# A change to a kernel

A Trainium2 kernel in Tile. Each change is traced through the code before it is run; then its result is given, and at the end why.

## The inputs

From the reference program:

~~~python
D_MODEL = 2048
BATCH = 1
SEQ = 256
DEPTH = 2
HEAD_DIM = 64
MIX_WIDTH = D_MODEL
A_WIDTH = MIX_WIDTH // 2
A_HEADS = A_WIDTH // HEAD_DIM
A_KV_HEADS = A_HEADS // 4
WINDOW = 128
B_WIDTH = MIX_WIDTH - A_WIDTH
POOL_WINDOWS = (2, 4, 8, 16)
POOL_GROUPS = len(POOL_WINDOWS)
POOL_GW = B_WIDTH // POOL_GROUPS
C_WIDTH = MIX_WIDTH // 2
C_HEADS = 4
C_DV = C_WIDTH // C_HEADS
C_DQK = C_DV // 2
C_CONV = 4
C_CHUNK = 64
FORGET_BIAS = 3.0
D_WIDTH = MIX_WIDTH - C_WIDTH
D_HEADS = D_WIDTH // HEAD_DIM
D_KV_HEADS = D_HEADS // 4
MOBA_BLOCK = 256
MOBA_TOPK = 3
MOBA_QCHUNK = 32
D_FF = 5632
FFN_CONV = 3
NORM_EPS = 1e-6
NEG_INF = -1e30
EVEN_IN = A_WIDTH + 2 * A_KV_HEADS * HEAD_DIM + B_WIDTH
ODD_IN = 2 * C_HEADS * C_DQK + 2 * C_WIDTH + 2 * C_HEADS + D_WIDTH + 2 * D_KV_HEADS * HEAD_DIM
N_EVEN = (DEPTH + 1) // 2
N_ODD = DEPTH // 2
kernel_name = 'hybrid_swa_pool_mlstm_moba_block'
_drawn_inputs = setup_inputs
def setup_inputs(seed: int = 0) -> dict:
    key = jax.random.key(seed)
    ks = jax.random.split(key, 25)
    D = D_MODEL
    def nrm(k, shape, s):
        return s * jax.random.normal(k, shape, jnp.float32)
    def gain(k, shape):
        return 1.0 + nrm(k, shape, 0.05)
    return {
        'x': nrm(ks[0], (BATCH, SEQ, D), 1.0),
        'c': nrm(ks[1], (BATCH, D), 1.0),
        'ada_w': nrm(ks[2], (DEPTH, D, 6 * D), D ** -0.5),
        'ada_b': nrm(ks[3], (DEPTH, 6 * D), 0.02),
        'norm_mix_pre': gain(ks[4], (DEPTH, D)),
        'norm_mix_post': gain(ks[5], (DEPTH, D)),
        'norm_ffn_pre': gain(ks[6], (DEPTH, D)),
        'norm_ffn_post': gain(ks[7], (DEPTH, D)),
        'ffn_w_up': nrm(ks[8], (DEPTH, D, 2 * D_FF), D ** -0.5),
        'ffn_conv_w': nrm(ks[9], (DEPTH, FFN_CONV, D_FF), FFN_CONV ** -0.5),
        'ffn_conv_b': nrm(ks[10], (DEPTH, D_FF), 0.02),
        'ffn_w_down': nrm(ks[11], (DEPTH, D_FF, D), D_FF ** -0.5),
        'ev_w_in': nrm(ks[12], (N_EVEN, D, EVEN_IN), D ** -0.5),
        'ev_w_out': nrm(ks[13], (N_EVEN, MIX_WIDTH, D), MIX_WIDTH ** -0.5),
        'ev_sinks': nrm(ks[14], (N_EVEN, A_HEADS), 1.0),
        'ev_pool_w': nrm(ks[15], (N_EVEN, POOL_GROUPS, POOL_GW, POOL_GW), POOL_GW ** -0.5),
        'ev_pool_b': nrm(ks[16], (N_EVEN, POOL_GROUPS, POOL_GW), 0.02),
        'ev_pool_scale': gain(ks[17], (N_EVEN, B_WIDTH)),
        'od_w_in': nrm(ks[18], (N_ODD, D, ODD_IN), D ** -0.5),
        'od_w_out': nrm(ks[19], (N_ODD, MIX_WIDTH, D), MIX_WIDTH ** -0.5),
        'od_conv_w': nrm(ks[20], (N_ODD, C_CONV, 2 * C_HEADS * C_DQK), C_CONV ** -0.5),
        'od_conv_b': nrm(ks[21], (N_ODD, 2 * C_HEADS * C_DQK), 0.02),
        'od_gate_b': jnp.concatenate([nrm(ks[22], (N_ODD, C_HEADS), 0.1),
                                      FORGET_BIAS + nrm(ks[23], (N_ODD, C_HEADS), 0.1)], axis=-1),
        'od_mh_norm': gain(ks[24], (N_ODD, C_WIDTH)),
    }
def setup_inputs(seed=0):
    import zlib
    import numpy as np
    out = dict(_drawn_inputs(seed))
    spreads = {}
    factors = {'ffn_conv_b': 6.084, 'ev_pool_b': 5.836, 'od_conv_b': 8.0, 'od_mh_norm': 13.896}
    for name, (base, spread) in spreads.items():
        noise = np.random.default_rng([zlib.crc32(name.encode()), seed]).standard_normal(out[name].shape)
        drawn = base * np.exp(spread * noise) if base else spread * noise
        out[name] = __import__('jax').numpy.asarray(drawn.astype(out[name].dtype))
    for name, factor in factors.items():
        out[name] = (out[name] * factor).astype(out[name].dtype)
    return out
~~~

## The kernel

This version passes the check below.

~~~python
from contextlib import ExitStack
import numpy as np
import concourse.bass as bass
import concourse.tile as tile
from concourse import mybir
from concourse._compat import with_exitstack
F32 = mybir.dt.float32
F32R = mybir.dt.float32r
AF = mybir.ActivationFunctionType
OP = mybir.AluOpType
AX = mybir.AxisListType
PSUM = bass.MemoryType.PSUM
D = 2048
T = 256
NK = D // 128
FF = 5632
NF = FF // 128
EPS = 1e-6
FAR = -2.6e32
FF_CHUNKS = ((0, 16), (16, 16), (32, 12))
N0 = 12
SH_M, SC_M, GT_M, SH_F, SC_F, GT_F = range(6)
DVE_ADA = ([(0, GT_M, b) for b in range(NK)] + [(0, s, b) for b in range(8, NK) for s in (SC_F, SH_F)]
           + [(0, GT_F, b) for b in range(NK)]
           + [(1, s, b) for s in (SC_M, SH_M, GT_M, SC_F, SH_F, GT_F) for b in range(NK)])
PAIRS = [(8 * t + j, 8 * t + 4 + j) for t in range(2) for j in range(4)]
HEADS = np.array([64 * h + e for pr in PAIRS for h in pr for e in range(64)])
def cols(v):
    return v.reshape(-1, 128).T
def w_tiles(w):
    k, m = w.shape
    return w.reshape(k // 128, 128, m // 128, 128).transpose(2, 1, 0, 3)
def w_halves(w):
    k, m = w.shape
    return w.reshape(2, 8, 128, m // 256, 256).transpose(3, 0, 2, 1, 4).reshape(-1, 128, 8, 256)
def w_quarters(w):
    k, m = w.shape
    w = w.reshape(4, 4, 128, m // 512, 4, 128).transpose(0, 3, 2, 4, 1, 5)
    return w.reshape(4, m // 512, 128, 16, 128)
def w_moving(w):
    k, m = w.shape
    return w.reshape(k // 512, 4, 128, m // 512, 512).transpose(3, 0, 2, 1, 4)
def ada_quarters(sc, sh):
    w = np.stack([sc.reshape(D, 4, 4, 4, 32), sh.reshape(D, 4, 4, 4, 32)], axis=4)
    w = w.transpose(1, 0, 3, 4, 2, 5).reshape(4, 8, 2, 128, 1024)
    return w.transpose(0, 1, 3, 2, 4)
class Smalls:
    def __init__(self):
        self.at, self.n = {}, 0
    def add(self, name, n):
        self.at[name] = (self.n, n)
        self.n += n
SM = Smalls()
for l in range(2):
    SM.add(f"ada_b{l}", 96)
    for nm in ("norm_mix_pre", "norm_mix_post", "norm_ffn_pre", "norm_ffn_post"):
        SM.add(f"{nm}{l}", NK)
    SM.add(f"ffn_w{l}", 3 * NF)
    SM.add(f"ffn_b{l}", NF)
SM.add("pool_b", 8)
SM.add("pool_scale", 8)
SM.add("sinks", 16)
SM.add("od_w", 32)
SM.add("od_b", 8)
SM.add("mh", 8)
SM.add("gate_b", 2)
def lay_out(i):
    f = lambda n: np.asarray(i[n])
    a = {}
    a["x"] = f("x")[0]
    c = f("c")[0]
    a["c_col"] = cols(c)
    a["c_row"] = c[None]
    aw = f("ada_w")
    sec = lambda l, s: aw[l][:, s * D:(s + 1) * D]
    a["ada_m"] = ada_quarters(sec(0, SC_M), sec(0, SH_M))
    a["ada_f"] = ada_quarters(sec(0, SC_F), sec(0, SH_F))
    a["ada_dve"] = np.stack([sec(l, s)[:, 128 * b:128 * b + 128].T for l, s, b in DVE_ADA])
    ev = f("ev_w_in")[0]
    a["ev_first"] = w_quarters(np.concatenate([ev[:, 1024:1280], ev[:, :1024][:, HEADS], ev[:, 1536:1792]], axis=1))
    a["ev_v"] = w_halves(ev[:, 1280:1536])
    a["ev_p"] = w_tiles(ev[:, 1792:])
    wo = f("ev_w_out")[0]
    a["ev_out"] = w_moving(np.concatenate([wo[:1024][HEADS], wo[1024:]]))
    a["pool_w"] = f("ev_pool_w")[0].reshape(4, 2, 128, 256).transpose(2, 0, 1, 3)
    od = f("od_w_in")[0]
    a["od_qk"] = w_tiles(od[:, :1024])
    a["od_v"] = w_halves(od[:, 1024:2048])
    a["od_o"] = w_tiles(od[:, 2048:3072])
    g = od[:, 3072:3080]
    z = np.zeros((D, 28), g.dtype)
    a["od_g"] = np.concatenate([g[:, :4], z, g[:, 4:]], axis=1).reshape(NK, 128, 36).transpose(1, 0, 2)
    a["od_q"] = w_tiles(od[:, 3080:4104][:, HEADS])
    a["od_k"] = w_tiles(od[:, 4104:4360])
    a["od_vd"] = w_halves(od[:, 4360:4616])
    wo = f("od_w_out")[0]
    a["od_out"] = w_moving(np.concatenate([wo[1024:][HEADS], wo[:1024]]))
    up, dn = f("ffn_w_up"), f("ffn_w_down")
    a["up"] = np.stack([w_tiles(up[l]) for l in range(2)])
    a["down"] = np.stack([w_moving(dn[l]) for l in range(2)])
    sm = np.zeros((128, SM.n), np.float32)
    def put(name, v):
        o, n = SM.at[name]
        sm[:, o:o + n] = v
    for l in range(2):
        put(f"ada_b{l}", cols(f("ada_b")[l]))
        for nm in ("norm_mix_pre", "norm_mix_post", "norm_ffn_pre", "norm_ffn_post"):
            put(f"{nm}{l}", cols(f(nm)[l]))
        put(f"ffn_w{l}", np.concatenate([cols(f("ffn_conv_w")[l][j]) for j in range(3)], axis=1))
        put(f"ffn_b{l}", cols(f("ffn_conv_b")[l]))
    put("pool_b", cols(f("ev_pool_b")[0].reshape(-1)))
    put("pool_scale", cols(f("ev_pool_scale")[0]))
    put("sinks", np.broadcast_to(f("ev_sinks")[0], (128, 16)))
    put("od_w", np.concatenate([cols(f("od_conv_w")[0][j]) for j in range(4)], axis=1))
    put("od_b", cols(f("od_conv_b")[0]))
    put("mh", cols(f("od_mh_norm")[0]))
    gb = np.zeros((128, 2), np.float32)
    gb[0:4, 0] = f("od_gate_b")[0][:4]
    gb[0:4, 1] = f("od_gate_b")[0][4:]
    put("gate_b", gb)
    a["smalls"] = sm
    return {k: np.ascontiguousarray(v) for k, v in a.items()}
@with_exitstack
def trunk(ctx: ExitStack, tc: tile.TileContext, A, out):
    nc = tc.nc
    const = ctx.enter_context(tc.tile_pool(name="const", bufs=1))
    wst = ctx.enter_context(tc.tile_pool(name="wst", bufs=4))
    whp = ctx.enter_context(tc.tile_pool(name="whp", bufs=6))
    wlp = ctx.enter_context(tc.tile_pool(name="wlp", bufs=5))
    gr = ctx.enter_context(tc.tile_pool(name="gr", bufs=41))
    sml = ctx.enter_context(tc.tile_pool(name="sml", bufs=4))
    pp = ctx.enter_context(tc.tile_pool(name="pp", bufs=8, space=PSUM))
    ALL = slice(None)
    def granule(dt=F32, shape=(128, 2, T)):
        return gr.tile(list(shape), dt, name="g", tag="g")
    def half(name, dt=F32):
        return sml.tile([128, T], dt, name=name, tag="t", bufs=4)
    def bank(shape):
        return pp.tile(list(shape), F32, name="ps", tag="ps")
    smalls = const.tile([128, SM.n], F32, name="smalls")
    c_col = const.tile([128, NK], F32, name="c_col")
    c_rep = const.tile([128, NK, 32], F32, name="c_rep")
    c_row = const.tile([128, D], F32, name="c_row")
    X = [const.tile([128, D], F32, name=f"x{t}") for t in range(2)]
    nc.sync.dma_start(c_col, A["c_col"])
    nc.scalar.activation(c_col, c_col, AF.Silu)
    nc.vector.tensor_copy(c_rep, c_col[:, :, None].to_broadcast([128, NK, 32]))
    def x_part(t, c):
        return X[t][:, 512 * c:512 * c + 512]
    def sm(name, j=None, n=1):
        o, w = SM.at[name]
        return smalls[:, o:o + w] if j is None else smalls[:, o + j:o + j + n]
    ones = const.tile([128, 128], F32, name="ones")
    nc.vector.memset(ones, 1.0)
    ones_r = const.tile([128, 128], F32R, name="ones_r")
    nc.vector.tensor_copy(ones_r, ones)
    ident = const.tile([128, 128], F32, name="ident")
    nc.gpsimd.affine_select(ident, ones, pattern=[[-1, 128]], compare_op=OP.is_equal, fill=0.0,
                            base=0, channel_multiplier=1)
    eps = const.tile([128, 1], F32, name="eps")
    nc.vector.memset(eps, EPS)
    dist = const.tile([128, 384], F32, name="dist")
    def distances(windowed):
        for q0, cs in ((0, slice(0, 128)), (128, slice(128, 384))):
            n = cs.stop - cs.start
            d = dist[:, cs]
            nc.gpsimd.iota(d, pattern=[[1, n]], base=-q0, channel_multiplier=-1, allow_small_or_imprecise_dtypes=True)
            nc.gpsimd.affine_select(d, d, pattern=[[-1, n]], compare_op=OP.is_ge, fill=FAR,
                                    base=q0, channel_multiplier=1)
            if windowed and q0:
                nc.gpsimd.affine_select(d, d, pattern=[[1, n]], compare_op=OP.is_gt, fill=FAR,
                                        base=128 - q0, channel_multiplier=-1)
        return dist
    after = const.tile([128, T], F32, name="after")
    nc.gpsimd.memset(after, 0.0)
    nc.gpsimd.affine_select(after, after, pattern=[[1, T]], compare_op=OP.is_ge, fill=-1e32,
                            base=0, channel_multiplier=-1)
    class Behind:
        gen, pace, due, fillers = iter(()), 0.0, 0.0, []
        def step(self):
            self.due += self.pace
            while self.due >= 1:
                self.due -= 1
                next(self.gen, None)
            for f in list(self.fillers):
                if next(f, 1) == 1:
                    self.fillers.remove(f)
        def fill(self, f):
            self.fillers.append(f)
            return f
        def drain(self, *fs):
            for f in fs:
                for _ in f:
                    pass
                if f in self.fillers:
                    self.fillers.remove(f)
        def finish(self):
            for _ in self.gen:
                pass
    behind = Behind()
    def load(src, shape=(128, NK, 128)):
        w = wst.tile(list(shape), F32, name="w", tag="w")
        nc.sync.dma_start(w, src)
        return w
    def split(src, hi, lo):
        nc.scalar.activation(hi, src, AF.Copy)
        nc.vector.tensor_tensor(lo, src, hi.bitcast(F32), op=OP.subtract)
    def load_split(src, shape=(128, NK, 128)):
        w = load(src, shape)
        n = shape[1]
        parts = []
        for i in range(2):
            a, b = (n // 2) * i, n if i else n // 2
            hi = whp.tile([128, b - a, shape[2]], F32R, name="whi", tag="whi")
            lo = wlp.tile([128, b - a, shape[2]], F32R, name="wlo", tag="wlo")
            split(w[:, a:b, :], hi, lo)
            parts.append((hi, lo))
        behind.step()
        def at(i):
            hi, lo = parts[i // (n // 2) if i < n else 1]
            i %= n // 2
            return hi[:, i, :], lo[:, i, :]
        return at
    def mm3(ps, lhs, rhs, first, last, **kw):
        (lh, ll), (rh, rl) = lhs, rhs
        nc.tensor.matmul(ps, lh, rh, start=first, stop=False, **kw)
        nc.tensor.matmul(ps, lh, rl, start=False, stop=False, **kw)
        nc.tensor.matmul(ps, ll, rh, start=False, stop=last, **kw)
    def products(srcs, act, nk=NK):
        W = [load_split(s, (128, nk, 128)) for s in srcs]
        PS = [bank((128, T)) for _ in srcs]
        for k in range(nk):
            for w, ps in zip(W, PS):
                mm3(ps, w(k), act(k), k == 0, k == nk - 1)
        return PS
    def product(src, act):
        return products([src], act)[0]
    def tok(a, t):
        return tuple(p[:, 128 * t:128 * t + 128] for p in a)
    def product_tok(srcs, act, dst):
        ps = [bank((128, 256)) for _ in range(2)]
        for h, src in enumerate(srcs):
            w = load_split(src, (128, 8, 256))
            for k in range(8):
                for t in range(2):
                    mm3(ps[t], tok(act(8 * h + k), t), w(k), h + k == 0, h == 1 and k == 7)
        for t in range(2):
            nc.scalar.activation(dst[:, t, :], ps[t], AF.Copy)
    mod = {(l, s): const.tile([128, NK], F32, name=f"mod{l}{s}") for l in range(2) for s in range(6)}
    ada_b = lambda l, s: sm(f"ada_b{l}", s * NK, NK)
    def ada_pair(name, q, sc, sh):
        ps = bank((128, 8, 32))
        for k2 in range(8):
            w = load(A[name][q, k2], (128, 2, 1024))
            for r in range(2):
                k = 2 * k2 + r
                for j in range(4):
                    nc.tensor.matmul(ps[32 * j:32 * j + 32], c_rep[:, k, :], w[:, r, 256 * j:256 * j + 256],
                                     start=k == 0, stop=k == NK - 1, tile_position=(0, 32 * j))
            if k2 < 7:
                yield
        tr = sml.tile([128, 8, 32], F32, name="tr", tag="t", bufs=4)
        nc.vector.transpose(tr.rearrange("p a b -> p (a b)"), ps.rearrange("p a b -> p (a b)"))
        c = slice(4 * q, 4 * q + 4)
        for s, a in ((sc, 0), (sh, 4)):
            nc.vector.tensor_tensor(mod[0, s][:, c], tr[:, a:a + 4, 0], ada_b(0, s)[:, c], op=OP.add)
        yield
    def ada_rows(n0, n1):
        for n in range(n0, n1):
            l, s, b = DVE_ADA[n]
            m = mod[l, s][:, b:b + 1]
            w = load(A["ada_dve"][n], (128, 1, D))[:, 0, :]
            nc.vector.scalar_tensor_tensor(w, w, 1.0, c_row, op0=OP.mult, op1=OP.mult, accum_out=m)
            nc.vector.tensor_tensor(m, m, ada_b(l, s)[:, b:b + 1], op=OP.add)
            yield
    def rstd2(ss):
        st = sml.tile([128, 2, 2], F32, name="r2", tag="r2", bufs=3)
        m, r = st[:, 0, :], st[:, 1, :]
        nc.vector.tensor_reduce(m, ss, axis=AX.X, op=OP.add)
        nc.scalar.activation(m, m, AF.Sqrt, bias=eps, scale=1.0 / D)
        nc.vector.reciprocal(r, m)
        return r
    def sums():
        return sml.tile([128, 2, 4], F32, name="ss", tag="ss", bufs=4)
    def square_sum(src, acc):
        nc.scalar.activation(granule(shape=(128, 512)), src, AF.Square, accum_out=acc)
    class Norm:
        def __init__(self, ss, l, sc, sh, gain):
            r = rstd2(ss)
            self.diag = []
            for t in range(2):
                d = sml.tile([128, 128], F32, name="diag", tag="diag", bufs=2)
                nc.vector.tensor_scalar(d, ident, r[:, t:t + 1], None, op0=OP.mult)
                self.diag.append(d)
            self.s = sml.tile([128, NK], F32, name="s", tag="s", bufs=2)
            self.sc, self.b, self.gain = mod[l, sc], mod[l, sh], sm(gain)
            self.H = {}
        def scale(self, c):
            nc.vector.scalar_tensor_tensor(self.s[:, c], self.sc[:, c], 1.0, self.gain[:, c], op0=OP.add, op1=OP.mult)
        def tile(self, k):
            if k not in self.H:
                ps = bank((128, T))
                for t in range(2):
                    nc.tensor.matmul(ps[:, 128 * t:128 * t + 128], X[t][:, 128 * k:128 * k + 128], self.diag[t],
                                     start=True, stop=True)
                h = half("h")
                nc.scalar.activation(h, ps, AF.Identity, scale=self.s[:, k:k + 1], bias=self.b[:, k:k + 1])
                g = granule(F32R)
                nc.vector.tensor_copy(g[:, 0, :], h)
                nc.vector.tensor_tensor(g[:, 1, :], h, g[:, 0, :].bitcast(F32), op=OP.subtract)
                self.H[k] = g[:, 0, :], g[:, 1, :]
            return self.H[k]
    def preload_sqrt(src):
        d = sml.tile([128, 1], F32, name="d", tag="d", bufs=1)
        nc.scalar.activation(d, src, AF.Sqrt)
    class Post:
        def __init__(self, l, gt, gain):
            self.l, self.gt, self.gain = l, gt, gain
            self.Y = {}
            self.ss = sums()
        def gates(self):
            a = sml.tile([128, NK], F32, name="a", tag="a", bufs=1)
            ar = sml.tile([128, 2, NK], F32R, name="ar", tag="ar", bufs=1)
            nc.vector.tensor_tensor(a, mod[self.l, self.gt], sm(self.gain), op=OP.mult)
            nc.vector.tensor_copy(ar[:, 0, :], a)
            nc.vector.tensor_tensor(ar[:, 1, :], a, ar[:, 0, :].bitcast(F32), op=OP.subtract)
            def diagonals(q):
                dg = []
                for e in range(2):
                    dg.append(granule(F32R, (128, 4, 128)))
                    nc.vector.tensor_tensor(dg[e], ident[:, None, :].to_broadcast([128, 4, 128]),
                                            ar[:, e, 4 * q:4 * q + 4].bitcast(F32)[:, :, None].to_broadcast([128, 4, 128]),
                                            op=OP.mult)
                return dg
            dg = diagonals(0)
            yield
            self.row = []
            for q in range(4):
                ps = bank((128, 512))
                for e in range(2):
                    nc.tensor.matmul(ps, ones_r, dg[e].rearrange("p a b -> p (a b)"), start=e == 0, stop=e == 1)
                if q < 3:
                    dg = diagonals(q + 1)
                self.row.append(granule(shape=(128, 512)))
                nc.scalar.activation(self.row[q], ps, AF.Copy)
                yield
        def take(self, c, PS, first, last):
            for t in range(2):
                ps = PS[t]
                if first:
                    self.Y[c, t] = granule(shape=(128, 512))
                y = self.Y[c, t]
                if first and last:
                    square_sum(ps, self.ss[:, t, c:c + 1])
                    nc.vector.tensor_tensor(y, ps, self.row[c], op=OP.mult)
                elif first:
                    nc.scalar.activation(y, ps, AF.Copy)
                else:
                    nc.vector.tensor_tensor(y, ps, y, op=OP.add)
                    if last:
                        square_sum(y, self.ss[:, t, c:c + 1])
                        nc.vector.tensor_tensor(y, y, self.row[c], op=OP.mult)
        def finish(self, each):
            r = rstd2(self.ss)
            for c in range(4):
                for t in range(2):
                    x = x_part(t, c)
                    nc.vector.scalar_tensor_tensor(x, self.Y[c, t], r[:, t:t + 1], x, op0=OP.mult, op1=OP.add)
                    each(t, c, x)
        def finish_norm(self, *norm):
            ss = sums()
            self.finish(lambda t, c, x: square_sum(x, ss[:, t, c:c + 1]))
            n = Norm(ss, *norm)
            n.scale(ALL)
            return n.tile
    def product_rows(srcs, acts, post, c, first, last):
        if last and c == 0:
            post.filler = behind.fill(post.gates())
        ps = [bank((128, 512)) for _ in range(2)]
        n = len(acts)
        for q, src in enumerate(srcs):
            w = load_split(src, (128, 4, 512))
            for k in range(4):
                a = acts[4 * q + k]
                for t in range(2):
                    mm3(ps[t], tok(a, t), w(k), q + k == 0, 4 * q + k == n - 1)
        if last and c == 3:
            behind.drain(post.filler)
        post.take(c, ps, first, last)
        if last and c == 1:
            preload_sqrt(post.ss[:, 0, 0:1])
    def key_halves(PS):
        kz = []
        for ps in PS:
            g = granule()
            nc.gpsimd.memset(g, 0.0)
            for e in range(2):
                nc.scalar.activation(g[64 * e:64 * e + 64, e, :], ps[64 * e:64 * e + 64, :], AF.Copy)
                kz.append(g[:, e, :])
        return kz
    def scores(q, kz, mask, h, sink):
        ps = bank((128, 384))
        nc.tensor.matmul(ps[:, 0:128], q[:, 0:128], kz[:, 0:128], start=True, stop=True)
        nc.tensor.matmul(ps[:, 128:384], q[:, 128:256], kz, start=True, stop=True)
        p = sml.tile([128, 384], F32, name="p", tag="p", bufs=6)
        nc.vector.scalar_tensor_tensor(p, mask, 2.0 ** (-(h + 1) / 2), ps, op0=OP.mult, op1=OP.add)
        st = sml.tile([128, 8], F32, name="st", tag="st", bufs=4)
        nm, den, es, rc = (st[:, 2 * i:2 * i + 2] for i in range(4))
        seg = (slice(0, 128), slice(128, 384))
        for i in range(2):
            nc.vector.reduce_max(nm[:, i:i + 1], p[:, seg[i]], axis=AX.X)
        if sink is None:
            nc.vector.tensor_scalar(nm, nm, -1.0, None, op0=OP.mult)
        else:
            nc.vector.tensor_scalar(nm, nm, sink, -1.0, op0=OP.max, op1=OP.mult)
            nc.scalar.activation(es, nm, AF.Exp, bias=sink)
        for i in range(2):
            nc.scalar.activation(p[:, seg[i]], p[:, seg[i]], AF.Exp, bias=nm[:, i:i + 1],
                                 accum_out=den[:, i:i + 1])
        if sink is not None:
            nc.vector.tensor_tensor(den, den, es, op=OP.add)
        nc.vector.reciprocal(rc, den)
        for i in range(2):
            nc.vector.tensor_scalar(p[:, seg[i]], p[:, seg[i]], rc[:, i:i + 1], None, op0=OP.mult)
        return p
    def attention(Q, kz, v, mask, sinks, mix):
        P = None
        for t in range(len(PAIRS) + 1):
            while len(Q) <= min(t, len(PAIRS) - 1):
                yield
            PT = []
            if t:
                for p in P:
                    ps = bank((128, 384))
                    for i in range(3):
                        nc.tensor.transpose(ps[:, 128 * i:128 * i + 128], p[:, 128 * i:128 * i + 128], ident)
                    PT.append(sml.tile([128, 384], F32, name="pt", tag="p", bufs=6))
                    nc.scalar.activation(PT[-1], ps, AF.Copy)
            if t < len(PAIRS):
                P = [scores(Q[t], kz[h // 4], mask, h, None if sinks is None else sinks(h)) for h in PAIRS[t]]
            if t:
                po = bank((128, T))
                for e, h in enumerate(PAIRS[t - 1]):
                    o = po[64 * e:64 * e + 64]
                    vs = lambda i: v[:, i, 64 * (h // 4):64 * (h // 4) + 64]
                    nc.tensor.matmul(o, vs(0), PT[e][:, 0:256], start=True, stop=False, tile_position=(0, 64 * e))
                    nc.tensor.matmul(o[:, 128:256], vs(1), PT[e][:, 256:384], start=False, stop=True,
                                     tile_position=(0, 64 * e))
                split(po, *mix(t - 1))
            yield
    class Copies:
        def __init__(self):
            self.g, self.e = None, 1
        def new(self):
            self.e ^= 1
            if self.e == 0:
                self.g = granule()
            return self.g[:, self.e, :]
        def copy(self, ps, **kw):
            d = self.new()
            nc.scalar.activation(d, ps, AF.Copy, **kw)
            return d
    def new_mix():
        M = {}
        def mix(k):
            if k not in M:
                g = granule(F32R)
                M[k] = g[:, 0, :], g[:, 1, :]
            return M[k]
        return mix
    def tiles(name):
        a = A[name]
        return [a[i] for i in range(a.shape[0])]
    def project_out(name, mix, post):
        for c in range(4):
            product_rows([A[name][c, q] for q in range(4)], [mix(k) for k in range(NK)], post, c, True, True)
        return post
    def pool_consts():
        t = const.tile([128, 16], F32, name="pos")
        nc.gpsimd.iota(t, pattern=[[1, 16]], base=1, channel_multiplier=0, allow_small_or_imprecise_dtypes=True)
        r = const.tile([128, 4, 16], F32, name="rec")
        for g in range(4):
            nc.vector.tensor_scalar(r[:, g, :], t, float(2 << g), None, op0=OP.min)
        nc.vector.reciprocal(r, r)
        return r
    def pool_tile(g, ps, rec):
        pd = sml.tile([128, 16 + T], F32, name="pd", tag="p", bufs=6)
        nc.gpsimd.memset(pd[:, 0:16], 0.0)
        nc.scalar.activation(pd[:, 16:], ps, AF.Copy)
        s = pd
        for i in range(g + 1):
            n, lag = (2 << i) - 1, 1 << i
            z = sml.tile([128, 16 + T], F32, name="pz", tag="p", bufs=6)
            nc.gpsimd.tensor_tensor(z[:, n:], s[:, n:], s[:, n - lag:16 + T - lag], op=OP.add)
            s = z
        d = half("pdiff")
        nc.vector.scalar_tensor_tensor(d, s[:, 16:], 1.0 / (2 << g), pd[:, 16:], op0=OP.mult, op1=OP.subtract)
        nc.vector.tensor_tensor(d[:, 0:16], s[:, 16:32], rec[:, g, :], op=OP.mult)
        nc.vector.tensor_tensor(d[:, 0:16], d[:, 0:16], pd[:, 16:32], op=OP.subtract)
        return d
    def pool_group(g, ds, pw, mix):
        for m in range(2):
            ps = bank((128, T))
            for k in range(2):
                nc.tensor.matmul(ps, pw[:, g, k, 128 * m:128 * m + 128], ds[k], start=k == 0, stop=k == 1)
            j = 2 * g + m
            y = half("py")
            nc.vector.tensor_scalar(y, ps, sm("pool_b", j), sm("pool_scale", j), op0=OP.add, op1=OP.mult)
            split(y, *mix(8 + j))
    def even_layer():
        quarters = [ada_pair("ada_m", q, SC_M, SH_M) for q in range(4)]
        for _ in range(4):
            next(quarters[0])
        for t in range(2):
            for c in range(4):
                nc.sync.dma_start(x_part(t, c), A["x"][128 * t:128 * t + 128, 512 * c:512 * c + 512])
        nc.sync.dma_start(smalls, A["smalls"])
        ss = sums()
        for t in range(2):
            for c in range(4):
                square_sum(x_part(t, c), ss[:, t, c:c + 1])
        norm = Norm(ss, 0, SC_M, SH_M, "norm_mix_pre0")
        acc = [bank((128, 2, T)) for _ in range(N0 // 2)]
        PS = [acc[m // 2][:, m % 2, :] for m in range(N0)]
        for _ in quarters[0]:
            pass
        for q in range(4):
            norm.scale(slice(4 * q, 4 * q + 4))
            for k in range(4 * q, 4 * q + 4):
                norm.tile(k)
            W = [load_split(A["ev_first"][q, g]) for g in range(N0 // 4)]
            if q == 0:
                nc.sync.dma_start(c_row, A["c_row"].to_broadcast([128, D]))
                nc.scalar.activation(c_row, c_row, AF.Silu)
            for m in range(N0):
                for k in range(4):
                    mm3(PS[m], W[m // 4](4 * (m % 4) + k), norm.tile(4 * q + k),
                        q + k == 0 and m % 2 == 0, q == 3 and k == 3, skip_group_check=True)
                if q < 3 and m in (7, 9):
                    next(quarters[q + 1])
            if q < 3:
                for _ in quarters[q + 1]:
                    pass
        act = norm.tile
        kz = key_halves(PS[0:2])
        Q = Copies()
        Q = [Q.copy(ps, scale=0.125) for ps in PS[2:10]]
        behind.pace = 3.0
        v = granule()
        product_tok(tiles("ev_v"), act, v)
        rec = pool_consts()
        pw = load(A["pool_w"], (128, 4, 2, 256))
        mix = new_mix()
        att = behind.fill(attention(Q, kz, v, distances(True), lambda h: sm("sinks", h), mix))
        ds = [pool_tile(0, PS[10], rec), pool_tile(0, PS[11], rec)]
        next(att)
        pool_group(0, ds, pw, mix)
        src = tiles("ev_p")
        for g in range(1, 4):
            ds = []
            for e in range(2):
                ps = product(src[2 * g - 2 + e], act)
                ds.append(pool_tile(g, ps, rec))
            pool_group(g, ds, pw, mix)
        post = Post(0, GT_M, "norm_mix_post0")
        behind.drain(att)
        return project_out("ev_out", mix, post)
    def gate_rows(act):
        w = load_split(A["od_g"], (128, NK, 36))
        ps = bank((128, T))
        for k in range(NK):
            mm3(ps[0:36, :], w(k), act(k), k == 0, k == NK - 1)
        raw = granule(shape=(128, T))
        nc.gpsimd.memset(raw, 0.0)
        nc.scalar.activation(raw[0:36, :], ps[0:36, :], AF.Copy)
        return raw
    def gates(raw, res):
        pf = bank((128, T))
        nc.tensor.matmul(pf[0:4, :], ident[:, 32:36], raw, start=True, stop=True)
        fi = granule()
        f, i = fi[0:4, 0, :], fi[0:4, 1, :]
        gb = sm("gate_b")
        nc.vector.tensor_scalar(f, pf[0:4, :], gb[0:4, 1:2], None, op0=OP.add)
        nc.vector.tensor_scalar(i, raw[0:4, :], gb[0:4, 0:1], None, op0=OP.add)
        ea = granule()
        e, lf = ea[0:4, 0, :], ea[0:4, 1, :]
        nc.scalar.activation(e, f, AF.Abs)
        nc.scalar.activation(e, e, AF.Exp, scale=-1.0)
        nc.scalar.activation(e, e, AF.Ln, bias=1.0)
        nc.vector.scalar_tensor_tensor(lf, f, 0.0, e, op0=OP.min, op1=OP.subtract)
        bm = granule()
        zero, b = bm[0:4, 0, :], bm[0:4, 1, :]
        nc.vector.memset(zero, 0.0)
        nc.vector.tensor_tensor_scan(b, lf, zero, 0.0, op0=OP.add, op1=OP.add)
        gm = granule()
        nc.gpsimd.memset(gm, 0.0)
        ib = granule(shape=(128, T))
        nc.gpsimd.memset(ib, 0.0)
        nc.vector.tensor_tensor(ib[0:4, :], i, b, op=OP.subtract)
        nc.vector.tensor_tensor_scan(gm[0:4, 0, :], ib[0:4, :], zero, 0.0, op0=OP.max, op1=OP.max)
        nc.vector.tensor_tensor(gm[0:4, 1, :], b, gm[0:4, 0, :], op=OP.add)
        yield
        yield
        pc = bank((128, 2, 4))
        for t in range(2):
            nc.tensor.matmul(pc[:, t, :], ib[:, 128 * t:128 * t + 128], ident[:, 0:4], start=True, stop=True)
        ibc = sml.tile([128, 2, 4], F32, name="ibc", tag="ibc", bufs=1)
        nc.vector.tensor_copy(ibc, pc)
        res += [gm, ibc]
    def mlstm(QK, V, gates, done):
        W, FL, NUM, SUM = {}, {}, {}, {}
        keep = Copies()
        while len(gates) < 2:
            yield
        gm, ibc = gates
        def weights(h):
            q, k = QK[h], QK[4 + h]
            sel = sml.tile([128, 128], F32, name="sel", tag="t", bufs=4)
            nc.vector.tensor_scalar(sel, ones, ident[:, h:h + 1], None, op0=OP.mult)
            pg = bank((128, 2, T))
            nc.tensor.matmul(pg, sel, gm, start=True, stop=True)
            w = sml.tile([128, 384], F32, name="wd", tag="p", bufs=6)
            nc.vector.scalar_tensor_tensor(w[:, 0:256], pg[:, 0, :], -1.0, after, op0=OP.mult, op1=OP.add)
            nc.vector.scalar_tensor_tensor(w[:, 256:384], pg[:, 0, 128:256], -1.0, after[:, 0:128],
                                           op0=OP.mult, op1=OP.add)
            nc.scalar.activation(w[:, 0:256], w[:, 0:256], AF.Exp, bias=ibc[:, 0, h:h + 1])
            nc.scalar.activation(w[:, 256:384], w[:, 256:384], AF.Exp, bias=ibc[:, 1, h:h + 1])
            FL[h] = half("fl")
            nc.scalar.activation(FL[h], pg[:, 1, :], AF.Exp, scale=-1.0)
            ps = bank((128, 384))
            nc.tensor.matmul(ps[:, 0:256], k[:, 0:128], q, start=True, stop=True)
            nc.tensor.matmul(ps[:, 256:384], k[:, 128:256], q[:, 128:256], start=True, stop=True)
            nc.vector.scalar_tensor_tensor(w, ps, 128.0 ** -0.5, w, op0=OP.mult, op1=OP.mult)
            W[h] = w
        def values(h):
            w, fl = W[h], FL[h]
            pd = bank((128, T))
            nc.tensor.matmul(pd, ones, w[:, 0:256], start=True, stop=False)
            nc.tensor.matmul(pd[:, 128:256], ones, w[:, 256:384], start=False, stop=True)
            den = half("den")
            nc.scalar.activation(den, pd, AF.Abs)
            nc.vector.tensor_tensor(fl, den, fl, op=OP.max)
            nc.vector.reciprocal(fl, fl)
            NUM[h] = granule()
            SUM[h] = granule()
            for m in range(2):
                pn = bank((128, T))
                vs = lambda t: V[h][:, t, 128 * m:128 * m + 128]
                nc.tensor.matmul(pn, vs(0), w[:, 0:256], start=True, stop=False)
                nc.tensor.matmul(pn[:, 128:256], vs(1), w[:, 256:384], start=False, stop=True)
                nc.vector.tensor_tensor(NUM[h][:, m, :], pn, fl, op=OP.mult)
                nc.scalar.activation(SUM[h][:, m, :], NUM[h][:, m, :], AF.Square)
        def squares(h):
            pr = bank((128, T))
            for m in range(2):
                nc.tensor.matmul(pr, ones, SUM[h][:, m, :], start=m == 0, stop=m == 1)
            SUM[h] = keep.copy(pr)
        for i in range(6):
            while len(V) < min(i, 4):
                yield
            if i < 4:
                weights(i)
            if 0 < i < 5:
                values(i - 1)
            if i > 1:
                squares(i - 2)
            yield
        for h in range(4):
            ms = SUM[h]
            nc.scalar.activation(ms, ms, AF.Sqrt, bias=eps, scale=1.0 / 256)
            nc.vector.reciprocal(ms, ms)
            nc.vector.tensor_tensor(NUM[h], NUM[h], ms[:, None, :].to_broadcast([128, 2, T]), op=OP.mult)
            done.append(NUM[h])
            if h % 2:
                yield
    def odd_layer(act):
        kz = key_halves(products(tiles("od_k"), act))
        v = granule()
        product_tok(tiles("od_vd"), act, v)
        Q = []
        qc = Copies()
        mix = new_mix()
        att = behind.fill(attention(Q, kz, v, distances(False), None, mix))
        for src in tiles("od_q"):
            Q.append(qc.copy(product(src, act), scale=0.125))
        G = []
        gate = behind.fill(gates(gate_rows(act), G))
        keep = Copies()
        QK = []
        for t, src in enumerate(tiles("od_qk")):
            ps = product(src, act)
            z = keep.new()
            cw = lambda j: sm("od_w", 8 * j + t)
            nc.scalar.activation(z, ps, AF.Identity, scale=cw(3), bias=sm("od_b", t))
            for lag in (1, 2, 3):
                nc.vector.scalar_tensor_tensor(z[:, lag:], ps[:, :T - lag], cw(3 - lag), z[:, lag:],
                                               op0=OP.mult, op1=OP.add)
            QK.append(z)
        behind.drain(gate)
        for z in QK:
            nc.scalar.activation(z, z, AF.Silu)
        src = tiles("od_v")
        C, V = [], []
        mem = behind.fill(mlstm(QK, V, G, C))
        for h in range(4):
            v = granule()
            product_tok(src[2 * h:2 * h + 2], act, v)
            V.append(v)
        behind.drain(att)
        O = Copies()
        os = []
        post = Post(1, GT_M, "norm_mix_post1")
        def finish(t):
            c, o = C[t // 2][:, t % 2, :], os[t]
            nc.vector.scalar_tensor_tensor(c, c, sm("mh", t), o, op0=OP.mult, op1=OP.mult)
            split(c, *mix(8 + t))
        n = 0
        for t, src in enumerate(tiles("od_o")):
            ps = product(src, act)
            os.append(O.new())
            nc.scalar.activation(os[t], ps, AF.Sigmoid)
            while n < t and n // 2 < len(C):
                finish(n)
                n += 1
        behind.drain(mem)
        for t in range(n, 8):
            finish(t)
        return project_out("od_out", mix, post)
    def ffn(l, act):
        post = Post(l, GT_F, f"norm_ffn_post{l}")
        up = A["up"][l]
        dn = A["down"][l]
        cw = lambda j, t: sm(f"ffn_w{l}", NF * j + t)
        for ci, (f0, n) in enumerate(FF_CHUNKS):
            hid = []
            for f in range(f0, f0 + n):
                if f == 0:
                    pg, pu = products([up[NF + f], up[f]], act)
                else:
                    pg = product(up[NF + f], act)
                    pu = product(up[f], act)
                z = half("z")
                nc.scalar.activation(z, pg, AF.Identity, scale=cw(2, f), bias=sm(f"ffn_b{l}", f))
                for lag in (1, 2):
                    nc.vector.scalar_tensor_tensor(z[:, lag:], pg[:, :T - lag], cw(2 - lag, f), z[:, lag:],
                                                   op0=OP.mult, op1=OP.add)
                nc.scalar.activation(z, z, AF.Gelu_apprx_tanh)
                nc.vector.tensor_tensor(z, pu, z, op=OP.mult)
                g = granule(F32R)
                hid.append((g[:, 0, :], g[:, 1, :]))
                split(z, *hid[-1])
            last = ci == len(FF_CHUNKS) - 1
            for c in range(4):
                product_rows([dn[c, f0 // 4 + q] for q in range(n // 4)], hid, post, c, ci == 0, last)
        return post
    def turns(*gens):
        gens = list(gens)
        while gens:
            for g in list(gens):
                if next(g, 1) == 1:
                    gens.remove(g)
                else:
                    yield
    def chain(*gens):
        for g in gens:
            yield from g
    behind.gen = chain(ada_rows(0, NK), turns(ada_rows(NK, 2 * NK), chain(*(ada_pair("ada_f", q, SC_F, SH_F) for q in range(2)))))
    post = even_layer()
    behind.finish()
    behind.gen = ada_rows(2 * NK, len(DVE_ADA))
    for l in range(2):
        if l:
            act = post.finish_norm(1, SC_M, SH_M, "norm_mix_pre1")
            behind.pace = 0.6
            post = odd_layer(act)
        act = post.finish_norm(l, SC_F, SH_F, f"norm_ffn_pre{l}")
        behind.pace = 0.6
        post = ffn(l, act)
    post.finish(lambda t, c, x: nc.sync.dma_start(out[128 * t:128 * t + 128, 512 * c:512 * c + 512], x))
def kernel(**inputs):
    import concourse.bacc as _bacc
    from concourse.bass_utils import run_bass_kernel_spmd as _run
    nc = _bacc.Bacc("TRN2", target_bir_lowering=False, num_devices=1)
    arrays, aps = {}, {}
    for name, a in lay_out(inputs).items():
        arrays[f"in_{name}_dram"] = a
        aps[name] = nc.dram_tensor(f"in_{name}_dram", a.shape, mybir.dt.from_np(a.dtype), kind="ExternalInput").ap()
    out = nc.dram_tensor("out_0_dram", (T, D), F32, kind="ExternalOutput").ap()
    with tile.TileContext(nc) as tc:
        trunk(tc, aps, out)
    r = _run(nc, [arrays], core_ids=[0])
    return np.asarray(r.results[0]["out_0_dram"])[None]
~~~

## The check

Each version is built for the chip and then run in the instruction-level simulator with its race detector on. The run must end, and the outputs must be finite and agree with the reference within bounds. A version can fail by a data race, a semaphore race, a deadlock, NaN or inf, wrong values, a read of memory that it has not written, or a refusal by the build. The simulator fills memory that was never written with NaN and refuses most reads of bytes that still belong to an earlier tile. Tile gives a tile its slot at its first write; tiles of one tag take their slots in the order in which the code first writes them, while other ready work may be reordered; a deadlock over slots is found when the kernel is built.

## Change 1, to the kernel above

~~~diff
--- before.py
+++ after.py
@@ -545,7 +545,7 @@
         kz = key_halves(PS[0:2])
         Q = Copies()
         Q = [Q.copy(ps, scale=0.125) for ps in PS[2:10]]
-        behind.pace = 3.0
+        behind.pace = 3.6
         v = granule()
         product_tok(tiles("ev_v"), act, v)
         rec = pool_consts()
@@ -764,7 +764,8 @@
     def chain(*gens):
         for g in gens:
             yield from g
-    behind.gen = chain(ada_rows(0, NK), turns(ada_rows(NK, 2 * NK), chain(*(ada_pair("ada_f", q, SC_F, SH_F) for q in range(2)))))
+    behind.gen = chain(turns(ada_rows(0, NK), chain(*(ada_pair("ada_f", q, SC_F, SH_F) for q in range(2)))),
+                       ada_rows(NK, 2 * NK))
     post = even_layer()
     behind.finish()
     behind.gen = ada_rows(2 * NK, len(DVE_ADA))
~~~

### Trace

1. The diff in order.
   - Hunk 1: `behind.pace` goes from 3.0 to 3.6 in `even_layer`. It sets how many `next(self.gen)` calls each `load_split` makes. No shape or pool changes.
   - Hunk 2: `behind.gen` now interleaves `ada_rows(0, NK)` with both `ada_pair("ada_f", …)` generators, and runs `ada_rows(NK, 2 * NK)` last. It touches `mod[0, GT_M]`, `mod[0, SC_F]`, `mod[0, SH_F]`, tag "w" (4 slots), tag "ps" (8 banks) and tag "t" (4 slots).

2. What the generators write. `DVE_ADA` 0..15 are `(0, GT_M, b)`; 16..31 are `SC_F`/`SH_F` for b = 8..15. `ada_pair` for q = 0, 1 fills columns 0..7 of `SC_F` and `SH_F`. Each pair yields 8 times (k2 = 0..6, then the end), so the total is 16 + 16 + 16 = 48 items, as before. Column coverage is unchanged.

3. Who reads `mod[0, GT_M]`? Apart from the rows' own in-place bias add, only `Post.gates`, with `nc.vector.tensor_tensor(a, mod[self.l, self.gt], …)` over all 16 columns. Its first `next` comes from the first `behind.step()` after `post.filler = behind.fill(post.gates())`. Question: are all 16 rows emitted by then, now that they advance at half rate?

4. Steps counted from the pace line.
   - `ev_v` is 2048×256, so `w_halves` gives 2 sources: steps 1 and 2.
   - `load(A["pool_w"], …)` is a plain `load` and makes no step.
   - `ev_p` holds 2560 − 1792 = 768 columns, so 6 tiles: steps 3 to 8.
   - `behind.drain(att)` makes no step.
   - The first `load_split` of `project_out` is step 9, where `gates` starts.

5. Items emitted at pace 3.6. Cumulative due is 3.6, 7.2, 10.8, 14.4, 18.0, 21.6, 25.2, 28.8, 32.4; whole items are 3, 7, 10, 14, 18, 21, 25, 28, 32. Rounding could turn step 5 into 17, but the running sum at step 9 is still 32.4, far from an integer. Under `turns`, row n is item 2n + 1: row 0 at 1, row 7 at 15, row 15 at 31. Item 31 lies within 32. The body of row 15, with its bias add, runs before its `yield`.

6. Order inside step 9: `step` empties the `while self.due >= 1` loop before `for f in list(self.fillers)`. Rows 14 and 15 (items 29 and 31) are therefore emitted before the gates read, and Tile's dependence tracking orders the read behind them. The margin is one item, yet it holds by count. At the earlier pace 3.0 it would have been 27 and the read would have met unwritten columns; hunk 1 closes that.

7. Inputs of the earlier `ada_pair` and rows. `c_rep` is written at the top; `c_row` and its Silu are emitted at q == 0; `smalls` is loaded before the norm. Pace is 0.0 until hunk 1, so no item precedes these writes.

8. PSUM banks, since pairs now begin at item 2 in step 1. `acc[0]`..`acc[4]` are evacuated by `key_halves` and `Q.copy` before `product_tok`. At step 2 the open banks are `acc[5]`, one ada bank and the two `product_tok` banks: 4 of 8. Could attention exceed this? At steps 3 to 8 `product` calls `load_split` before `bank`, so no product bank is open; there are the ada bank and attention's five (two transposes, two scores, one `po`), each consumed within the trip. Step 9 onward has two `product_rows` banks, one ada bank and one gates bank. No wait for a slot depends on a later release.

9. Tag "w": `pw` holds one slot from step 2 to the last `pool_group`. Every ada tile is loaded and consumed within its own item, so the other three slots keep turning over.

10. Tag "t": `tr` is allocated at a pair's eighth item: items 16 (step 5) and 32 (step 9). Step 5 is g = 2, e = 0, where the g = 1 `pdiff` tiles are already consumed in code. Step 9 is in `project_out`, with none pending. One `tr` fits in 4 slots.

11. End of the chain. Item 33 finds rows and pairs both exhausted, `turns` returns, and row 16 follows. Items 33..48 are finished by step 14 (50.4), within the 16 loads of `project_out`; `behind.finish()` also drains before `finish_norm` reads `SC_F` and `SH_F`.

12. PE sharing: the ada group accumulates with other matmuls interleaved. The Trainium skill states that `first_mm` clears bits only in its own bank and the quadrants it writes; the ada tile owns its bank and each j has its own quadrant, so partial sums survive.

13. Weighing: the riskiest access is the `GT_M` read in `gates`, satisfied at 32 items against 31 needed, through the `while` loop preceding the fillers. No slot cycle or unordered access appeared. The forecast is that the version passes.

Verdict before the run: it passes the check (chance of passing: 93 in 100).

### Result

The version passed the check.

## Why change 1 passed

A near version read memory that it had not written, or went out of bounds:

~~~text
RuntimeError: Attempt to read data for sbuf tensor mod02_101 (id: 20) accessed memory that's partially uninitialized
~~~

From that version to this one:

~~~diff
--- before.py
+++ after.py
@@ -546,5 +546,5 @@
         Q = Copies()
         Q = [Q.copy(ps, scale=0.125) for ps in PS[2:10]]
-        behind.pace = 3.0
+        behind.pace = 3.6
         v = granule()
         product_tok(tiles("ev_v"), act, v)
~~~

The fragile place is the first trip of `Post.gates`, which reads all 16 columns of `mod[0, GT_M]`. `turns` now alternates the gate rows with `ada_pair` items, so row n is item 2n + 1 and row 15 is item 31.

The read comes in the ninth `behind.step()` after the pace is set. Two steps come from `ev_v`, six from `ev_p`, and one from the first load of `project_out`. At 3.6 the running sum there is 32.4, so 32 items are emitted. `step` runs `while self.due >= 1` before it advances `self.fillers`, so row 15 precedes the read in code and Tile orders the two.

The near version differs only in `behind.pace`. At 3.0 the ninth step ends at item 27, which is row 13. Columns 14 and 15 of `mod02` (layer 0, section `GT_M` = 2) are unwritten, and the message names `mod02` as "partially uninitialized". The message names no reading instruction; `gates` is the likely reader.

In the starting kernel `chain(ada_rows(0, NK), …` emitted all 16 rows first, within six steps at 3.0. The deciding rule, that a read needs an earlier write, comes from the check and the message; the counts come from the code.

On a chip. No chip run of this version is shown, and a pass in the simulator leaves that open.

The trace in hindsight. Steps 4 to 6 decided it: nine steps, 32 items against 31 needed, and generator before fillers. Step 6 also gave 27 items at pace 3.0, which the near version's error bears out.

Step 8 is false where it says "Step 9 onward has two product_rows banks, one ada bank and one gates bank". The second pair ends at item 32, inside step 9, and the gates bank is first allocated at step 10, so those two are never open together. The bank total is lower and the finding stands.

The pass settles, for this build, the slot doubts of steps 8 to 10. No step leaned on left-out lines.

To carry over. When a paced background generator is reordered, count the items emitted by the step at which each result is first read, and compare that with the index of the last item that read needs.
